# Hybrid pooling and state-space layer with gated feed-forward and RMS norms

A Trainium2 kernel in Tile, and a series of changes to it. Each change is traced through the code, then its result is given.

The kernel loads 592 tokens in five chunks, normalises them, transposes them on TensorE and stores each value as a high and a low F32R part. Each `Unit` splits a weight block the same way, runs three matmuls per 128-row block into PSUM tiles of the tags "mm" (3 banks) and "px" (5 banks), and passes the sums to its post function in `finish`. `run` walks a list of units and plain steps and splits weights two units ahead, most of them through two "wh" and two "wl" slots. The opening is issued in a hand-written order under `tc.manual_schedule()`. There as elsewhere, tracked reads and writes of tiles and the slot counts of each tag order the engines.

## The inputs

The reference program's inputs, by name, type and shape:

~~~text
x_prompt: float32 [1, 512, 1024]
x_sample: float32 [8, 8, 1024]
state_pool: float32 [1, 8, 15, 1024]
state_conv: float32 [1, 8, 3, 3072]
state_ssm: float32 [1, 8, 32, 64, 128]
state_ffn: float32 [1, 8, 2, 5632]
meta_tokens: float32 [16, 1024]
norm1_w: float32 [1, 1024]
w_in: float32 [1, 1024, 8224]
pool_w: float32 [1, 4, 256, 256]
pool_scale: float32 [1, 1024]
w_pool_out: float32 [1, 1024, 1024]
conv_w: float32 [1, 4, 3072]
conv_b: float32 [1, 3072]
dt_bias: float32 [1, 32]
a_log: float32 [1, 32]
d_skip: float32 [1, 32]
ssd_norm_w: float32 [1, 2048]
w_ssd_out: float32 [1, 2048, 1024]
w_o: float32 [1, 1024, 1024]
norm2_w: float32 [1, 1024]
w_up: float32 [1, 1024, 5632]
ffn_conv_w: float32 [1, 3, 5632]
ffn_conv_b: float32 [1, 5632]
w_down: float32 [1, 2816, 1024]
final_norm_w: float32 [1024]
~~~

## The kernel

This version passes the check below. Parts that the changes do not touch are left out, as marked.

~~~python
from contextlib import ExitStack
import concourse.bass as bass
import concourse.tile as tile
from concourse import mybir
from concourse.masks import make_identity
from concourse._compat import with_exitstack
F32 = mybir.dt.float32
F32R = mybir.dt.float32r
AF = mybir.ActivationFunctionType
ALU = mybir.AluOpType
NMETA, NP, NB, NJ = 16, 512, 8, 8
LP = NMETA + NP
NS = NB * NJ
T = LP + NS
A0 = 14
NA = T - A0
NY = T - NMETA
DM = 1024
KD = DM // 128
OFF_Z, OFF_X, OFF_B, OFF_C, OFF_DT, OFF_GA, OFF_GB = 1024, 3072, 5120, 5632, 6144, 6176, 7200
DFF = 2816
NF = DFF // 128
EPS = 1e-6
FULL = ((0, 296), (296, 592))
ALIVE = ((14, 304), (304, 592))
WBUFS = 2
PXB = 5
GHALF = ((0, 288), (288, 576))
CHUNKS = ((0, 128), (128, 128), (256, 128), (384, 128), (512, 80))
# ... lines 30 to 37 left out
):
    nc = tc.nc
    V, S, G, PE, DMA = nc.vector, nc.scalar, nc.gpsimd, nc.tensor, nc.sync
    cp = ctx.enter_context(tc.tile_pool(name="cp", bufs=1))
    wp = ctx.enter_context(tc.tile_pool(name="wp", bufs=1))
    ep = ctx.enter_context(tc.tile_pool(name="ep", bufs=1))
    sp = ctx.enter_context(tc.tile_pool(name="sp", bufs=1))
    pp = ctx.enter_context(tc.tile_pool(name="pp", bufs=1, space=bass.MemoryType.PSUM))
    dp = ctx.enter_context(tc.tile_pool(name="dp", bufs=1, space=bass.MemoryType.DRAM))
    count = [0]
    def nm(s):
        count[0] += 1
        return f"{s}{count[0]}"
    def slot(shape, dt=F32):
        return sp.tile(shape, dt, tag="T", bufs=9, name=nm("t"))
    def big(shape, dt=F32):
        return sp.tile(shape, dt, tag="S", bufs=20, name=nm("s"))
    def ext_tile(w=728):
        return ep.tile([128, w], F32, tag="ext", bufs=3, name=nm("ext"))
    def acc_tile(shape=(128, 620)):
        return ep.tile(list(shape), F32, tag="acc", bufs=3, name=nm("acc"))
    def tmp_tile(shape=(128, 512)):
        return ep.tile(list(shape), F32, tag="tmp", bufs=3, name=nm("tmp"))
    def mm_tile():
        return pp.tile([128, 512], F32, tag="mm", bufs=8 - PXB, name=nm("mm"))
    def px_tile():
        return pp.tile([128, 512], F32, tag="px", bufs=PXB, name=nm("px"))
    def f(ap):
        return ap.bitcast(F32)
    raws = {}
    def load_w(src, k0, kb, cols):
        key = (id(src), k0, kb, cols)
        if key not in raws:
            n = sum(w for _, w in cols)
            wr = wp.tile([128, 2048], F32, tag="wr", bufs=2, name=nm("wr"))[:, :kb * n].rearrange("p (k c) -> p k c", k=kb)
            o = 0
            for c, w in cols:
                DMA.dma_start(
                    out=wr[:, :, o:o + w],
                    in_=src[k0 * 128:(k0 + kb) * 128, c:c + w].rearrange("(k p) c -> p k c", p=128),
                )
                o += w
            if len(raws) == 2:
                del raws[next(iter(raws))]
            raws[key] = wr
        return raws[key]
    def split_w(wr, kb, n, spare=None):
        if n == 32:
            both = big([128, 16, 32], F32R)
            wh, wl = both[:, 0:8, :], both[:, 8:16, :]
        elif spare:
            both = spare([128, 4, 128], F32R)
            wh, wl = both[:, 0:2, :], both[:, 2:4, :]
        else:
            wh = wp.tile([128, 8, 128], F32R, tag="wh", bufs=WBUFS, name=nm("wh"))
            wl = wp.tile([128, 8, 128], F32R, tag="wl", bufs=WBUFS, name=nm("wl"))
        S.activation(wh[:, :kb, :n], wr, AF.Copy)
        V.tensor_tensor(wl[:, :kb, :n], wr, f(wh[:, :kb, :n]), ALU.subtract)
        return wh, wl
    def mm3(o, w, k, m, act, a, b, first, last):
        (wh, wl), (hi, lo) = w, act
        PE.matmul(o, wl[:, k, :m], hi[:, a:b], start=first, stop=False)
        PE.matmul(o, wh[:, k, :m], hi[:, a:b], start=False, stop=False)
        PE.matmul(o, wh[:, k, :m], lo[:, a:b], start=False, stop=last)
    pend, due = [], []
    class Unit:
        def __init__(self, raw, at, kbs, acts, halves, post, n=128):
            self.raw, self.at, self.kbs, self.acts, self.halves, self.post, self.n = raw, at, kbs, acts, halves, post, n
            self.ws, self.k_outer, self.new, self.late, self.spare = None, False, mm_tile, False, big
            self.mate, self.mates = None, False
        def split(self):
            if self.ws is None:
                wr = self.raw() if callable(self.raw) else load_w(*self.raw)
                self.ws, k0 = [], 0
                for kb in self.kbs:
                    w = split_w(wr[:, k0:k0 + kb, self.at:self.at + self.n], kb, self.n, self.spare if kb == 2 else None)
                    self.ws += [(w, k) for k in range(kb)]
                    k0 += kb
                self.pss = []
        def product(self, halves=None, piece=None):
            acts, K = self.acts(), len(self.ws)
            if halves is None:
                halves = self.halves
            if not piece:
                self.pss += [self.new() for _ in halves]
            pss = self.pss[-len(halves):]
            cuts = [1] * K if self.k_outer else self.kbs
            k0 = 0
            if piece is not None:
                k0, cuts = sum(cuts[:piece]), cuts[piece:piece + 1]
            for kb in cuts:
                for (a, b), ps in zip(halves, pss):
                    for k in range(k0, k0 + kb):
                        w, i = self.ws[k]
                        mm3(ps[:self.n, :b - a], w, i, self.n, acts[k], a, b, k == 0, k == K - 1)
                k0 += kb
        def finish(self):
            for fn in due:
                fn()
            due.clear()
            now = pend[:]
            pend.clear()
            if self.late:
                due.append(lambda: self.post(self.pss))
            else:
                self.post(self.pss)
            due[:0] = [fn() for fn in now]
    def run(seq, nxt_units=()):
        units = [x for x in seq if isinstance(x, Unit)] + list(nxt_units)[:2]
        for u in units[:2]:
            u.split()
        i = 2
        for x in seq:
            if isinstance(x, Unit):
                if x.mate:
                    x.product(piece=0)
                    x.mate.product(piece=0)
                    x.product(piece=1)
                elif x.mates:
                    x.product(piece=1)
                else:
                    x.product()
                x.finish()
                if i < len(units):
                    units[i].split()
                i += 1
            else:
                x()
    def weave(units, steps):
        out, done = [], 0
        for i, u in enumerate(units):
            out.append(u)
            upto = (len(steps) * (i + 1)) // len(units)
            out += steps[done:upto]
            done = upto
        return out + steps[done:]
    def pairs(n, dt, new=big):
        return [new([128, 2, T], dt) for _ in range(n // 2)]
    def blk(tiles, k):
        return tiles[k // 2][:, k % 2, :]
    def inv_root(v4, tmp, out):
        S.activation(tmp, v4, AF.Sqrt)
        V.reciprocal(out, tmp)
        V.tensor_tensor(out, out, v4, ALU.mult)
        V.tensor_tensor(out, out, tmp, ALU.add)
        V.reciprocal(out, out)
    def load_x(c):
        xt = slot([128, DM])
        if c == 0:
            DMA.dma_start(out=xt[0:16, :], in_=meta_tokens[:, :])
            DMA.dma_start(out=xt[16:128, :], in_=x_prompt[0, 0:112, :])
        elif c < 4:
            DMA.dma_start(out=xt, in_=x_prompt[0, 128 * c - 16:128 * c + 112, :])
        else:
            DMA.dma_start(out=xt[0:16, :], in_=x_prompt[0, 496:512, :])
            DMA.dma_start(out=xt[16:80, :], in_=x_sample.rearrange("b j d -> (b j) d"))
        return xt
    n1r = slot([1, DM])
    DMA.dma_start(out=n1r, in_=norm1_w[0:1, :])
    xts = [load_x(0)]
    n1b = slot([128, DM])
    xts += [load_x(c) for c in range(1, 5)]
    ident = cp.tile([128, 128], F32, name="ident")
    make_identity(nc, ident)
    ones = cp.tile([128, 128], F32, name="ones")
    V.memset(ones, 1.0)
    eps4 = cp.tile([128, 2], F32, name="eps4")
# ... lines 205 to 207 left out
    nv = cp.tile([128, 3, 8], F32, name="nv")
    POOLED, xin = (2, 4), list(xts)
    def tile_sq(c):
        q = CHUNKS[c][1]
        v, tmp = (nv[:q, i, c:c + 1] for i in range(2))
        S.activation(big([128, DM])[:q, :], xin[c][:q, :], AF.Square, accum_out=v)
        S.activation(tmp, v, AF.Sqrt, scale=0.25 / DM, bias=eps4[:q, 0:1])
    def tile_root(c):
        q = CHUNKS[c][1]
        v, tmp, r = (nv[:q, i, c:c + 1] for i in range(3))
        V.tensor_scalar(v, v, 0.25 / DM, EPS / 4, op0=ALU.mult, op1=ALU.add)
        V.reciprocal(r, tmp)
        V.scalar_tensor_tensor(r, r, v, tmp, op0=ALU.mult, op1=ALU.add)
        V.reciprocal(r, r)
    def tile_weight(c):
        q = CHUNKS[c][1]
        xw = big([128, DM])
        mul = G.tensor_tensor(xw[:q, :], xts[c][:q, :], n1b[:q, :], ALU.mult)
        tc.add_manual_dep(mul.ins, done[1].ins.name,
                          mybir.DependencyInfo(mybir.DependencyClass.Sync, mybir.DependencyReason.DATA),
                          reason="it would hold up VectorE")
        xts[c] = xw
    def tile_norm(c):
        q = CHUNKS[c][1]
        xt, r = xts[c][:q, :], nv[:q, 2, c:c + 1]
        if c in POOLED:
            S.activation(xt, xt, AF.Copy, scale=r)
        else:
            done[c] = V.scalar_tensor_tensor(xt, xt, r, n1b[:q, :], op0=ALU.mult, op1=ALU.mult)
    turned, done = {}, {}
    def tile_turn(c):
        q = CHUNKS[c][1]
        turned[c] = []
        for h in range(4):
            ps = px_tile().rearrange("p (k t) -> p k t", k=4)
            turned[c].append(ps)
            for k in range(2):
                PE.transpose(ps[:, k, :q], xts[c][:q, (2 * h + k) * 128:(2 * h + k + 1) * 128], ident[:q, :q])
    def tile_split(c):
        t0, q = CHUNKS[c]
        for h, ps in enumerate(turned[c]):
            hi, lo = hnh[h][:, :, t0:t0 + q], hnl[h][:, :, t0:t0 + q]
            S.activation(hi, ps[:, 0:2, :q], AF.Copy)
            V.tensor_tensor(lo, ps[:, 0:2, :q], f(hi), ALU.subtract)
    def spread_w():
        for u in range(2):
            ps = mm_tile()
            PE.matmul(ps, ones[0:1, :], n1r[:, 512 * u:512 * u + 512], start=True, stop=True)
            V.tensor_copy(n1b[:, 512 * u:512 * u + 512], ps)
    def warm_up(n):
        ps = mm_tile()
        for _ in range(n):
            PE.matmul(ps[:, 0:128], ones, ones, start=True, stop=True)
    hn = [(blk(hnh, k), blk(hnl, k)) for k in range(KD)]
    def in_units(cols, halves, post, n=128):
        out = []
        for i, c in enumerate(cols):
            if i % 2 == 0:
                two = cols[i:i + 2]
                if len(two) == 2 and two[1] == two[0] + 128:
                    load = ((two[0], 256),)
                else:
                    load = tuple((x, n) for x in two)
            out.append(Unit((w_in_m, 0, KD, load), 128 * (i % 2), [KD], lambda: hn, halves,
                            lambda pss, i=i: post(i, pss), n))
        return out
    def mat_units(src, k0, kbs, wide, acts, halves, post):
        out = []
        for m in range(KD):
            out.append(Unit((src, k0, sum(kbs), ((128 * wide * (m // wide), 128 * wide),)), 128 * (m % wide), kbs,
                            acts, halves, lambda pss, m=m: post(m, pss)))
        return out
    w_in_m, w_po_m, w_so_m, w_o_m, w_up_m, w_dn_m = (w[0] for w in (w_in, w_pool_out, w_ssd_out, w_o, w_up, w_down))
    plT = slot([128, 8, 124])
    prm = cp.tile([128, 8, 4], F32, name="prm")
    scT = cp.tile([128, 24, 29], F32, tag="feat", name="scT")
    rows = []
    def load_params():
        DMA.dma_start(out=o_sp[0, :, 0:7, :], in_=state_pool[0, :, 8:15, :])
        r = big([124, DM])
        DMA.dma_start(out=r[0:120, :], in_=state_pool[0].rearrange("b r c -> (b r) c"))
        DMA.dma_start(out=r[120:121, :], in_=pool_scale[0:1, :])
        DMA.dma_start(out=r[121:122, :], in_=norm2_w[0:1, :])
        DMA.dma_start(out=r[122:124, :], in_=ssd_norm_w[0].rearrange("(r c) -> r c", r=2))
        rows.append(r)
        for q in range(3):
            r = big([29, DM])
            cs = slice(q * DM, (q + 1) * DM)
            DMA.dma_start(out=r[0:24, :], in_=state_conv[0].rearrange("b r c -> (b r) c")[:, cs])
            DMA.dma_start(out=r[24:28, :], in_=conv_w[0, :, cs])
            DMA.dma_start(out=r[28:29, :], in_=conv_b[0:1, cs])
            rows.append(r)
    def params():
        for h in range(2):
            ps = px_tile()[:, :4 * 124].rearrange("p (k r) -> p k r", k=4)
            for k in range(4):
                PE.transpose(ps[:, k, :], rows[0][:, (4 * h + k) * 128:(4 * h + k + 1) * 128], ident[:124, :124])
            S.activation(plT[:, 4 * h:4 * h + 4, :], ps, AF.Copy)
        G.tensor_copy(prm, plT[:, :, 120:124])
        for q in range(3):
            ps = px_tile()[:, :8 * 29].rearrange("p (k r) -> p k r", k=8)
            for k in range(8):
                PE.transpose(ps[:, k, :], rows[1 + q][:, k * 128:(k + 1) * 128], ident[:29, :29])
            S.activation(scT[:, 8 * q:8 * q + 8, :], ps, AF.Copy)
        G.tensor_scalar(scT[:, :, 24:29], scT[:, :, 24:29], 0.5, None, op0=ALU.mult)
    def pscale(k):
        return prm[:, k, 0:1]
    def n2w(k):
        return prm[:, k, 1:2]
    def ssdw(k):
        return prm[:, k % 8, 2 + k // 8:3 + k // 8]
    WD = 224
    TAIL = slice(128, WD)
    hv = cp.tile([32, 2], F32, name="hv")
    al = cp.tile([128, 1], F32, name="al")
    def load_heads():
        for i, src in enumerate((dt_bias, d_skip)):
            DMA.dma_start(out=hv[:, i:i + 1], in_=src[0].rearrange("(h o) -> h o", o=1))
        for c in range(4):
            DMA.dma_start(out=al[32 * c:32 * c + 32, :], in_=a_log[0].rearrange("(h o) -> h o", o=1))
    cumD = dp.tile([4, 32, 128], F32, name="cumD")
    cumDt = dp.tile([32, 96], F32, name="cumDt")
    ecumD = dp.tile([4, 32, 128], F32, name="ecumD")
    ecumDt = dp.tile([32, 96], F32, name="ecumDt")
    TK = cp.tile([128, 3, 160], F32, name="TK")
    ecp = cp.tile([128, 2, 32], F32, name="ecp")
    spr = cp.tile([128, 304], F32, name="spr")
    el = spr[:, 0:160]
    elS = spr[:, 160:288].rearrange("p (b k) -> p b k", b=8)
    Dq = spr[:, 288:304]
    dd = {}
    def dt_post(i, pss):
        wa, wb = slot([128, 4, WD + 1]), slot([128, 4, WD + 1])
        xb, e, s, s2 = (wa[:, i, :WD] for i in range(4))
        G.memset(xb, 0.0)
        G.tensor_scalar(wa[:, 1, WD:WD + 1], al, -1.0, None, op0=ALU.mult)
        p0, p1 = pss
        for c in range(5):
            o = xb[32 * c:32 * c + 32, 0:128] if c < 4 else xb[0:32, TAIL]
            ps = p0[:32, 128 * c:128 * c + 128] if c < 2 else p1[:32, 128 * c - 256:128 * c - 128] if c < 4 else p1[:32, 240:336]
            V.tensor_scalar(o, ps, hv[:, 0:1], None, op0=ALU.add)
        S.activation(e, xb, AF.Abs)
        ea = wa[:, 1, :]
        S.activation(ea, ea, AF.Exp, scale=-1.0)
        dd.update(wa=wa, wb=wb)
    def dt_chain():
        wa, wb = dd["wa"], dd["wb"]
        xb, e, s, s2 = (wa[:, i, :WD] for i in range(4))
        V.tensor_scalar(s, e, 2.0, None, op0=ALU.add)
        V.reciprocal(s, s)
        V.tensor_tensor(s, s, e, ALU.mult)
        V.tensor_tensor(s2, s, s, ALU.mult)
        p = e
        V.tensor_scalar(p, s2, 1.0 / 15, None, op0=ALU.mult)
        for d in (13, 11, 9, 7, 5, 3):
            V.scalar_tensor_tensor(p, p, 1.0 / d, s2, op0=ALU.add, op1=ALU.mult)
        V.scalar_tensor_tensor(p, p, 1.0, s, op0=ALU.add, op1=ALU.mult)
        V.tensor_scalar(xb, xb, 0.0, None, op0=ALU.max)
        dt, da, cum, ecum = (wb[:, i, :WD] for i in range(4))
        V.scalar_tensor_tensor(dt, p, 2.0, xb, op0=ALU.mult, op1=ALU.add)
        V.memset(dt[0:32, 128:144], 0.0)
        V.tensor_scalar(da, dt, wa[:, 1, WD:WD + 1], None, op0=ALU.mult)
        reset = s
        G.memset(reset[0:32, TAIL], 1.0)
# ... lines 372 to 389 left out
        dd.update(dt=dt, cum=cum, ecum=ecum, dtw=dtw)
    def dt_spread():
        dt, cum, ecum, dtw = dd["dt"], dd["cum"], dd["ecum"], dd["dtw"]
        i32 = ident[:32, :32]
# ... lines 394 to 424 left out
    cm = cp.tile([128, 128], F32, name="cm")
    G.memset(cm, 1.0)
    G.affine_select(out=cm, in_=cm, pattern=[[1, 128]], compare_op=ALU.is_ge, fill=0.0, base=0, channel_multiplier=-1)
    tm = cp.tile([96, 96], F32, name="tm")
# ... lines 429 to 432 left out
    bm = cp.tile([96, 4], F32, name="bm")
# ... lines 434 to 441 left out
    SEG = 15 + NJ
    W = 15 + LP + NB * SEG
    def u_post(k, pss, halves=FULL):
        p0, p1 = pss
        ext = ext_tile(W + 1)
        smp = ext[:, 15 + LP:W].rearrange("p (b r) -> p b r", b=NB)
        G.memset(ext[:, 0:15], 0.0)
        G.tensor_copy(smp[:, :, 0:15], plT[:, k, 0:120].rearrange("p (b r) -> p b r", b=NB))
        m = halves[0][1]
        S.activation(ext[:, 15:15 + m], p0[:, :m], AF.Copy)
        S.activation(ext[:, 15 + m:543], p1[:, :LP - m], AF.Copy)
        S.activation(smp[:, :, 15:23], p1[:, LP - m:T - m].rearrange("p (b j) -> p b j", b=NB), AF.Copy)
        G.tensor_copy(un[:, k, 0:15], ext[:, 528:543])
        G.tensor_copy(un[:, k, 15:79].rearrange("p (b j) -> p b j", b=NB), smp[:, :, 15:23])
        if k % 2 == 0:
            dh.extend(pairs(2, F32R))
            dl.extend(pairs(2, F32R))
        g = k // 2
        win = 2 << g
        cur, step = ext, 1
        while step < win:
            nxt = ext_tile(W + 1)
            lo = 2 * step - 1
            V.tensor_tensor(nxt[:, lo:W], cur[:, lo:W], cur[:, lo - step:W - step], ALU.add)
            cur, step = nxt, 2 * step
        d = acc_tile()
        V.scalar_tensor_tensor(d[:, A0:LP], cur[:, 15 + A0:15 + LP], 1.0 / win, ext[:, 15 + A0:15 + LP],
                               op0=ALU.mult, op1=ALU.subtract)
        V.scalar_tensor_tensor(
            d[:, LP:T].rearrange("p (b j) -> p b j", b=NB),
            cur[:, 15 + LP:W].rearrange("p (b r) -> p b r", b=NB)[:, :, 15:23], 1.0 / win, smp[:, :, 15:23],
            op0=ALU.mult, op1=ALU.subtract)
        if win == 16:
            V.scalar_tensor_tensor(d[:, 14:15], cur[:, 29:30], 1.0 / 15, ext[:, 29:30], op0=ALU.mult, op1=ALU.subtract)
        S.activation(blk(dh, k)[:, A0:T], d[:, A0:T], AF.Copy)
        V.tensor_tensor(blk(dl, k)[:, A0:T], d[:, A0:T], f(blk(dh, k)[:, A0:T]), ALU.subtract)
    def u_state():
        urow = slot([79, DM])
        for h in range(2):
            ps = px_tile()
            for k in range(4):
                PE.transpose(ps[:79, 128 * k:128 * k + 128], un[:, 4 * h + k, :], ident)
            S.activation(urow[:, 512 * h:512 * h + 512], ps[:79, :], AF.Copy)
        DMA.dma_start(out=o_pp[0, 0], in_=urow[0:15, :])
        for b in range(NB):
            DMA.dma_start(out=o_sp[0, b, 7:15, :], in_=urow[15 + 8 * b:23 + 8 * b, :])
    def pool_post(m, pss):
        if m % 2 == 0:
            plh.extend(pairs(2, F32R))
            pll.extend(pairs(2, F32R))
        for (a, b), ps in zip(ALIVE, pss):
            hi, lo = blk(plh, m)[:, a:b], blk(pll, m)[:, a:b]
            S.activation(hi, ps[:, :b - a], AF.Copy, scale=pscale(m))
            V.scalar_tensor_tensor(lo, ps[:, :b - a], pscale(m), f(hi), op0=ALU.mult, op1=ALU.subtract)
    pool_m = []
    def pool_load():
        for i in range(2):
            t = slot([128, 2, 2, 256])
            for e in range(2):
                DMA.dma_start(out=t[:, e], in_=pool_w[0, 2 * i + e].rearrange("(k p) c -> p k c", p=128))
            pool_m.append(t)
# ... lines 503 to 510 left out
    mAD = dp.tile([KD, 128, NA], F32, name="mAD")
    gAD = dp.tile([KD, 128, NA], F32, name="gAD")
    tbD = dp.tile([KD, 128, NA], F32, name="tbD")
    def ga_post(m, pss):
        t = acc_tile()
        for (a, b), ps in zip(ALIVE, pss):
            S.activation(t[:, a - A0:b - A0], ps[:, :b - a], AF.Tanh, scale=0.5)
        DMA.dma_start(out=gAD[m], in_=t[:, :NA])
    def a_post(m, pss):
        t = ext_tile()
        DMA.dma_start(out=t[:, :NA], in_=gAD[m])
        for (a, b), ps in zip(ALIVE, pss):
            v = t[:, a - A0:b - A0]
            V.scalar_tensor_tensor(v, v, 1.0, ps[:, :b - a], op0=ALU.add, op1=ALU.mult)
        DMA.dma_start(out=mAD[m], in_=t[:, :NA])
    def gb_post(m, pss):
        t = acc_tile()
        for (a, b), ps in zip(ALIVE, pss):
            S.activation(t[:, a - A0:b - A0], ps[:, :b - a], AF.Tanh, scale=0.5)
        DMA.dma_start(out=tbD[m], in_=t[:, :NA])
    ncv = []
    xs, bcs = [], []
    def rows_at(dst, R, K, n, kb):
        k0 = kb - kb % n
        m = min(n, K - k0)
        return dst[:, R * k0 + kb - k0:R * (k0 + m):m].rearrange("p (i r) -> p i r", i=9)
    def conv_unit(kb, pss, dst):
        p0, p1 = pss
        ext = ext_tile()
# ... lines 540 to 561 left out
    def conv_post(g, i, pss):
        if i == 0:
            bcs.append(big([128, 2, T]))
        if i == 2:
            xs.extend(pairs(4, F32))
        kb = (16 + g, 20 + g, 4 * g, 4 * g + 1, 4 * g + 2, 4 * g + 3)[i]
        conv_unit(kb, pss, bcs[g][:, i, :] if i < 2 else blk(xs, 4 * g + i - 2))
    def conv_units(g):
        cols = [OFF_B + 128 * g, OFF_C + 128 * g] + [OFF_X + 128 * (4 * g + i) for i in range(4)]
        return in_units(cols, FULL, lambda i, pss: conv_post(g, i, pss))
    def rows_out(src, R, K, n, outs):
        for i, k0 in enumerate(range(0, K, n)):
            m = min(n, K - k0)
            if i % 4 == 0:
                ps, rw = px_tile(), slot([R * n, 4, 128])
            cs = slice(128 * (i % 4), 128 * (i % 4) + 128)
            PE.transpose(ps[:R * m, cs], src[:, R * k0:R * (k0 + m)], ident)
            S.activation(rw[:R * m, i % 4], ps[:R * m, cs], AF.Copy)
            for r0, r, out in outs:
                DMA.dma_start(out=out[:, 128 * k0:128 * (k0 + m)].rearrange("r (k c) -> r k c", c=128),
                              in_=rw[r0 * m:(r0 + r) * m, i % 4])
    def conv_states():
        rows_out(ncv[0], 27, 24, 4, ((0, 3, o_pc[0, 0]), (3, 24, o_sc[0].rearrange("b r c -> (b r) c"))))
    def rows_of(state, b, hs):
        return state[0, b, hs].rearrange("h p n -> (h p) n").rearrange("(j q) n -> q j n", q=128)
    def ssd_steps(g):
        hs = slice(8 * g, 8 * g + 8)
        st = {}
        def bt(i):
            return bcs[g][:, i, :]
        def x_(j):
            return blk(xs, 4 * g + j)
        def x2_(i):
            return xs[2 * g + i]
        def begin():
            st["hT"] = cp.tile([128, 512], F32, tag="hT", bufs=2, name=nm("hT"))
        def local(c):
            t0, q = (LP - 32, 96) if c == 4 else CHUNKS[c]
            ts_ = slice(t0, t0 + q)
            B, C = bt(0), bt(1)
# ... lines 602 to 616 left out
            xb = ep.tile([96, 640], F32, tag="xb", bufs=1, name=nm("xb")) if c == 4 else xp[:, 512:1152]
# ... lines 618 to 639 left out
        def decays(c):
            nt = 16 if c == 4 else 128
            ecb = slot([128, 4, 128])
            src = (ecumDt[hs, 16:32] if c == 4 else ecumD[c, hs, :]).rearrange("(j e) t -> e j t", e=2)
            for e_ in range(2):
                DMA.dma_start(out=ecb[64 * e_:64 * e_ + 64, :, :nt], in_=src[e_:e_ + 1].to_broadcast([64, 4, nt]))
            return ecb
        def carry(c):
# ... lines 648 to 655 left out
            if c == 4:
                Bq = ep.tile([96, 128], F32, tag="b3", bufs=1, name=nm("b3"))
# ... lines 658 to 687 left out
        def sample_in(u):
            if u == 0:
                Cp = ep.tile([128, NB, 32], F32, tag="Cp", bufs=1, name=nm("Cp"))
# ... lines 691 to 695 left out
            for b in range(4):
                mm = PE.matmul(psI[32 * b:32 * b + 32, :], st["Cp"][:, 4 * u + b, :], hS[b // 2][:, b % 2, :], start=True, stop=True)
                tc.add_manual_dep(mm.ins, st["turned"].ins.name,
# ... lines 699 to 709 left out
        def sample_x(u):
            xb = st[4][2][32 + 32 * u:64 + 32 * u, :]
            XB = slot([96, 2, 512], F32R)
# ... lines 713 to 715 left out
            b3 = ep.tile([96, 128], F32R, tag="b3", bufs=1, name=nm("b3"))
# ... lines 717 to 735 left out
        def end():
            psH = px_tile()
            for j in range(4):
                PE.transpose(psH[:, 128 * j:128 * j + 128], st["hT"][:, 128 * j:128 * j + 128], ident)
            hO = tmp_tile()
            S.activation(hO, psH, AF.Copy)
            DMA.dma_start(out=rows_of(o_ph, 0, hs), in_=hO.rearrange("q (j n) -> q j n", j=4))
        def go(fn, *a):
            return lambda: fn(*a)
        def ahead(c):
            st["e", c] = decays(c)
# ... lines 747 to 758 left out
    def rnorm(sq, n, use):
# ... lines 760 to 762 left out
        w = ep.tile([116, 3, 8], F32, tag="rn", bufs=1, name=nm("rn"))
# ... lines 764 to 766 left out
        def spread():
            pa, pb = px_tile(), px_tile()
            for c in range(5):
                o = pb[:, 0:116] if c == 4 else pa[:, 116 * c:116 * c + 116]
                PE.transpose(o, r[:, c:c + 1].to_broadcast([116, 128]), ident[:116, :116])
            use(pa[:, 0:464], 0, 464)
            use(pb[:, 2:116], 464, NA)
        return spread
    sums = {}
    def square_sum(key, src):
        if key not in sums:
            sums[key] = ep.tile([128, NA], F32, tag="sqs", bufs=1, name=nm("sqs"))
            S.activation(sums[key], src, AF.Square)
        else:
            t = acc_tile()
            S.activation(t[:, :NA], src, AF.Square)
            G.tensor_tensor(sums[key], sums[key], t[:, :NA], ALU.add)
    yn = []
    def z_post(k, pss):
        v = blk(xs, k)
        t = acc_tile()
        for (a, b), ps in zip(ALIVE, pss):
            w = t[:, a - A0:b - A0]
            S.activation(w, ps[:, :b - a], AF.Tanh, scale=0.5)
            V.scalar_tensor_tensor(w, w, 1.0, ps[:, :b - a], op0=ALU.add, op1=ALU.mult)
        V.scalar_tensor_tensor(v[:, A0:T], t[:, :NA], 0.5, v[:, A0:T], op0=ALU.mult, op1=ALU.mult)
        square_sum(k // 4, v[:, A0:T])
        if k % 4 == 3:
            pend.append(lambda: y_norm(k // 4))
    def y_norm(g):
        def use(r, a, b):
            for i in range(4 * g, 4 * g + 4):
                w = blk(xs, i)[:, A0 + a:A0 + b]
                V.scalar_tensor_tensor(w, w, ssdw(i), r, op0=ALU.mult, op1=ALU.mult)
        return rnorm(sums[g], 512, use)
    def y_split(g):
        yh, yl = pairs(4, F32R), pairs(4, F32R, slot)
        for i in range(4):
            w = blk(xs, 4 * g + i)[:, A0:T]
            hi, lo = blk(yh, i)[:, A0:T], blk(yl, i)[:, A0:T]
            S.activation(hi, w, AF.Copy)
            V.tensor_tensor(lo, w, f(hi), ALU.subtract)
            yn.append((blk(yh, i), blk(yl, i)))
    EARLY = ((0, 256), (256, 592))
    WARM = 6
    dt_unit = in_units([OFF_DT], EARLY, dt_post, 32)[0]
    u_units = in_units([128 * i for i in range(8)], FULL, u_post)
    for u in u_units[0:2]:
        u.raw = w_in_m, 0, KD, ((u.raw[3][0][0] + u.at, 128),)
        u.at = 0
    u_units[0].post = lambda pss: u_post(0, pss, EARLY)
    G_ = [conv_units(g) for g in range(4)]
    a_units = mat_units(w_po_m, 0, [8], 2, lambda: [(blk(plh, k), blk(pll, k)) for k in range(KD)], ALIVE, a_post)
    ga = in_units([OFF_GA + 128 * i for i in range(8)], ALIVE, ga_post)
    gb = in_units([OFF_GB + 128 * i for i in range(8)], ALIVE, gb_post)
    z = in_units([OFF_Z + 128 * i for i in range(16)], ALIVE, z_post)
    u_units[1].post = lambda pss: u_post(1, pss, EARLY)
    first = [dt_unit, u_units[0], u_units[1]]
    with tc.manual_schedule():
        warm_up(3)
        spread_w()
        warm_up(WARM)
        tile_sq(0)
        tile_root(0)
        tile_norm(0)
        tile_sq(1)
        tile_turn(0)
        warm_up(3)
        tile_root(1)
        tile_norm(1)
        tile_weight(2)
        tile_split(0)
        tile_sq(2)
        tile_turn(1)
        warm_up(3)
        first[0].split()
        tile_split(1)
        tile_root(2)
        tile_norm(2)
        tile_weight(4)
        for u in first:
            u.new = mm_tile
        first[0].product(EARLY[0:1])
        first[1].split()
        tile_sq(3)
        load_heads()
        tile_turn(2)
        first[1].product(EARLY[0:1])
        tile_root(3)
        tile_split(2)
        tile_norm(3)
        load_params()
        first[2].split()
        tile_turn(3)
        tile_sq(4)
        tile_root(4)
        first[2].product(EARLY[0:1])
        tile_norm(4)
        tile_split(3)
        tile_turn(4)
        tile_split(4)
        for u in first:
            u.new = px_tile
        first[0].product(EARLY[1:2])
        first[1].product(EARLY[1:2])
        u_units[2].split()
        first[2].product(EARLY[1:2])
    dt_unit.finish()
    params()
    u_units[0].finish()
    u_units[1].finish()
    def mix(a, b):
        out = sorted([((i + 0.5) / len(a), 0, x) for i, x in enumerate(a)] + [((i + 0.5) / len(b), 1, x) for i, x in enumerate(b)],
                     key=lambda t: t[:2])
        return [x for _, _, x in out]
    seq = u_units[2:3] + [dt_chain] + u_units[3:5] + [dt_spread] + u_units[5:6] + [pool_load] + u_units[6:] + G_[0][:2] + [u_state] + mix(ga, pool_units) + G_[0][2:]
    seq += weave(a_units + G_[1], ssd_steps(0))
    seq += weave(mix(G_[2], z[0:4]), ssd_steps(1))
    seq += weave(mix(G_[3], z[4:8]), ssd_steps(2))
    seq += weave([*gb[:2], *z[8:12], *gb[2:5]], ssd_steps(3))
    seq += [lambda: conv_states(), z[12], z[13], lambda: y_split(0), z[14], lambda: y_split(1), z[15], lambda: y_split(2),
            gb[5], gb[6], gb[7], lambda: y_split(3)]
    mh, ml = [], []
    def merge_post(m, pss):
        if m % 2 == 0:
            mh.extend(pairs(2, F32R))
            ml.extend(pairs(2, F32R))
        mA, tb = ext_tile(), acc_tile()
        DMA.dma_start(out=mA[:, :NA], in_=mAD[m])
        DMA.dma_start(out=tb[:, :NA], in_=tbD[m])
        for (a, b), ps in zip(ALIVE, pss):
            v = tb[:, a - A0:b - A0]
            hi, lo = blk(mh, m)[:, a:b], blk(ml, m)[:, a:b]
            V.scalar_tensor_tensor(v, v, 1.0, ps[:, :b - a], op0=ALU.add, op1=ALU.mult)
            V.tensor_tensor(v, v, mA[:, a - A0:b - A0], ALU.add)
            S.activation(hi, v, AF.Copy)
            V.tensor_tensor(lo, v, f(hi), ALU.subtract)
    ffT = cp.tile([128, 44, 20], F32, tag="feat", name="ffT")
    def ff_params():
        for q in range(6):
            n = min(8, 44 - 8 * q)
            rows = big([20, DM])
            cs = slice(q * DM, q * DM + 128 * n)
            DMA.dma_start(out=rows[0:16, :128 * n], in_=state_ffn[0].rearrange("b r c -> (b r) c")[:, cs])
            DMA.dma_start(out=rows[16:19, :128 * n], in_=ffn_conv_w[0, :, cs])
            DMA.dma_start(out=rows[19:20, :128 * n], in_=ffn_conv_b[0:1, cs])
            ps = px_tile()[:, :160].rearrange("p (k r) -> p k r", k=8)
            for k in range(n):
                PE.transpose(ps[:, k, :], rows[:, 128 * k:128 * k + 128], ident[:20, :20])
            S.activation(ffT[:, 8 * q:8 * q + n, :], ps[:, :n, :], AF.Copy)
        G.tensor_scalar(ffT[:, 0:NF, 16:20], ffT[:, 0:NF, 16:20], 0.5, None, op0=ALU.mult)
    merge = mat_units(w_so_m, 0, [8, 8], 1, lambda: yn, ALIVE, merge_post)
    run(seq, merge)
    x2 = pairs(KD, F32, slot)
    x2h, x2l, xr = [], [], []
    xTs = []
    def x_turn(m):
        xT = acc_tile()
        pa, pb = px_tile(), px_tile()
        for c, (t0, q) in enumerate(CHUNKS):
            o = pb[:, :q] if c == 4 else pa[:, t0:t0 + q]
            PE.transpose(o, xr[c][:q, 128 * m:128 * m + 128], ident[:q, :q])
        S.activation(xT[:, 0:512], pa, AF.Copy)
        S.activation(xT[:, 512:592], pb[:, :80], AF.Copy)
        xTs.append(xT)
# ... lines 932 to 949 left out
    def x2_norm():
        return rnorm(sums["n2"], DM, lambda r, a, b: S.activation(rs2[:, a:b], r, AF.Copy))
    nff, rs2 = slot([128, 18 * 44]), slot([128, NA])
    LF = LP - A0
    WF = LF + 8 * NB
    H0 = ALIVE[0][1] - A0
    def ffn_conv(kb, pss):
        ext = ext_tile()
        smp = ext[:, LF:LF + 80].rearrange("p (b r) -> p b r", b=NB)
# ... lines 959 to 971 left out
        return ext, acc, w
    def parts(ap):
        return ap[:, 0:NP], ap[:, 514:594].rearrange("p (b r) -> p b r", b=NB)[:, :, 0:8]
    gates = {}
    gh, gl = [], []
    def gate_post(j, pss):
        ext, acc, w = ffn_conv(j, pss)
        S.activation(ext[:, 0:w], acc[:, 0:w], AF.Tanh)
        V.scalar_tensor_tensor(ext[:, 0:w], ext[:, 0:w], 1.0, acc[:, 0:w], op0=ALU.add, op1=ALU.mult)
        gates[j] = ext
# ... lines 982 to 994 left out
    def ff_units(j0, nj):
        out = []
        for j in range(j0, j0 + nj):
            for o, post in ((0, gate_post), (NF, val_post)):
                c = 128 * (o + j - j % 2)
                out.append(Unit((w_up_m, 0, KD, ((c, 256),)), 128 * (j % 2), [KD], lambda: x2s, ALIVE,
                                lambda pss, j=j, post=post: post(j, pss)))
        return out
    def ff_states():
        rows_out(nff, 18, 44, 7, ((0, 2, o_pf[0, 0]), (2, 16, o_sf[0].rearrange("b r c -> (b r) c"))))
    fwb, yts = [], {}
    ssq = cp.tile([128, 5, 8], F32, name="ssq")
    G.memset(ssq, 1.0)
    LAST = ((0, 320), (320, 576))
    TILES = (((0, 128), (128, 128), (256, 64)), ((320, 128), (448, 128)))
    def down_post(m, halves, pss):
        v = blk(x2, m)
        for (a, b), ps in zip(halves, pss):
            o = v[:, NMETA + a:NMETA + b]
            V.tensor_tensor(o, o, ps[:, :b - a], ALU.add)
    def out_begin():
        fwb.append(big([128, DM]))
        DMA.dma_start(out=fwb[0], in_=final_norm_w.unsqueeze(0).to_broadcast([128, DM]))
    def out_block(h, m):
        v = blk(x2, m)
        ms = slice(128 * m, 128 * m + 128)
        if m == 0:
            yts[h] = [big([128, DM]) for _ in TILES[h]]
        for i, (t, n) in enumerate(TILES[h]):
            ps = px_tile()[:n, :128]
            PE.transpose(ps, v[:, NMETA + t:NMETA + t + n], ident)
            junk = tmp_tile()
            S.activation(junk[:n, :128], ps, AF.Square, accum_out=ssq[:n, 3 * h + i, m:m + 1])
            V.tensor_tensor(yts[h][i][:n, ms], ps, fwb[0][:n, ms], ALU.mult)
    rf = cp.tile([128, 3, 8], F32, name="rf")
    def out_half(h):
        cs = slice(3 * h, 3 * h + len(TILES[h]))
        v, tmp, r = (rf[:, i, cs] for i in range(3))
        V.tensor_reduce(v, ssq[:, cs, :], axis=mybir.AxisListType.X, op=ALU.add)
        V.tensor_scalar(v, v, 0.25 / DM, EPS / 4, op0=ALU.mult, op1=ALU.add)
        inv_root(v, tmp, r)
        for i, (t, n) in enumerate(TILES[h]):
            r = rf[:n, 2, 3 * h + i:3 * h + i + 1]
            for u in range(2):
                y = yts[h][i][:n, 512 * u:512 * u + 512]
                if i == 1:
                    S.activation(y, y, AF.Copy, scale=r)
                else:
                    V.tensor_scalar(y, y, r, None, op0=ALU.mult)
            y = yts[h][i]
            q = min(n, NP - t)
            if q > 0:
                DMA.dma_start(out=o_yp[0, t:t + q, :], in_=y[:q, :])
            if q < n:
                DMA.dma_start(out=o_ys.rearrange("b j d -> (b j) d"), in_=y[q:n, :])
    def down_units(j0, kbs, halves):
        return mat_units(w_dn_m, j0, kbs, 1, lambda: [(blk(gh, j0 + k), blk(gl, j0 + k)) for k in range(sum(kbs))], halves,
                         lambda m, pss: down_post(m, halves, pss))
    up = ff_units(0, 12)
    x_turn(0)
    run(o_units, up)
    x2s += [(blk(x2h, k), blk(x2l, k)) for k in range(KD)]
    pend.append(x2_norm)
    up[0].late, up[1].new, up[0].k_outer = True, px_tile, True
    down0 = down_units(0, [6, 6], GHALF)
    last = down_units(12, [8, 2], LAST)
    last[0].mate, last[1].mates, last[1].new = last[1], True, px_tile
    seq = up + down0 + ff_units(12, 10) + [out_begin, last[0]]
    for m in range(1, 6):
        seq += [last[m], *([ff_states] if m == 2 else []), lambda m=m: out_block(0, m - 1), lambda m=m: out_block(1, m - 1)]
    run(seq, last[6:])
    S.activation(eps4[:, 1:2], ssq[:, 0, 0:1], AF.Sqrt)
    last[7].split()
    for h in range(2):
        for m in (6, 7):
            u = last[m]
            u.product(LAST[h:h + 1])
            down_post(m, LAST[h:h + 1], u.pss[h:])
            if m == 7:
                out_block(h, 6)
                out_block(h, 7)
                out_half(h)
            elif h == 0:
                out_block(0, 5)
                out_block(1, 5)
_INS = ['x_prompt', 'x_sample', 'state_pool', 'state_conv', 'state_ssm', 'state_ffn', 'meta_tokens', 'norm1_w', 'w_in',
        'pool_w', 'pool_scale', 'w_pool_out', 'conv_w', 'conv_b', 'dt_bias', 'a_log', 'd_skip', 'ssd_norm_w', 'w_ssd_out',
        'w_o', 'norm2_w', 'w_up', 'ffn_conv_w', 'ffn_conv_b', 'w_down', 'final_norm_w']
_OUTS = [(1, 512, 1024), (8, 8, 1024), (1, 1, 15, 1024), (1, 1, 3, 3072), (1, 1, 32, 64, 128), (1, 1, 2, 5632),
         (1, 8, 15, 1024), (1, 8, 3, 3072), (1, 8, 32, 64, 128), (1, 8, 2, 5632)]
def kernel(**inputs):
    import numpy as _np
    import concourse.bacc as _bacc
    from concourse.bass_utils import run_bass_kernel_spmd as _run
    nc = _bacc.Bacc("TRN2", target_bir_lowering=False, num_devices=1)
    arrays, args = {}, []
    for name in _INS:
        a = _np.ascontiguousarray(inputs[name])
        arrays[f"in_{name}_dram"] = a
        args.append(nc.dram_tensor(f"in_{name}_dram", a.shape, mybir.dt.from_np(a.dtype), kind="ExternalInput").ap())
    for i, shape in enumerate(_OUTS):
        args.append(nc.dram_tensor(f"out_{i}_dram", shape, F32, kind="ExternalOutput").ap())
    with tile.TileContext(nc) as tc:
        hybrid_step(tc, *args)
    r = _run(nc, [arrays], core_ids=[0])
    return tuple(r.results[0][f"out_{i}_dram"] for i in range(len(_OUTS)))
~~~

## The check

Each version is built for the chip and then run in the instruction-level simulator with its race detector on. The run must end, and the outputs must be finite and agree with the reference within bounds. A version can fail by a data race (a PSUM bank conflict among them), a semaphore race, a deadlock, NaN or inf, wrong values, a read of memory that it has not written, or a refusal by the build. The simulator fills memory that was never written with NaN and refuses most reads of bytes that still belong to an earlier tile. Tile gives a tile its slot at its first write; tiles of one tag take their slots in the order in which the code first writes them, while other ready work may be reordered; a deadlock over slots is found when the kernel is built.

## Change 1, to the kernel above

~~~diff
--- before.py
+++ after.py
@@ -222,10 +222,7 @@
     def tile_weight(c):
         q = CHUNKS[c][1]
         xw = big([128, DM])
-        mul = G.tensor_tensor(xw[:q, :], xts[c][:q, :], n1b[:q, :], ALU.mult)
-        tc.add_manual_dep(mul.ins, done[1].ins.name,
-                          mybir.DependencyInfo(mybir.DependencyClass.Sync, mybir.DependencyReason.DATA),
-                          reason="it would hold up VectorE")
+        G.tensor_tensor(xw[:q, :], xts[c][:q, :], n1b[:q, :], ALU.mult)
         xts[c] = xw
     def tile_norm(c):
         q = CHUNKS[c][1]
~~~

The change removes the manual dependency that made each GpSimd multiply in `tile_weight` wait for the VectorE instruction recorded in `done[1]`. Two things are to be checked: whether that multiply is still ordered after the writes of `xts[c]` and `n1b` that it reads, and whether the "S" slot that `xw` takes is released by its earlier tile before the multiply writes it.

The multiply reads `xts[c][:q, :]`, which the DMAs of `load_x(c)` write, and `n1b[:q, :]`, which the two `V.tensor_copy` calls of `spread_w` write. Both writers stand earlier in the code, and each tracked read of a tile makes the GpSimd instruction wait for them. `done[1]` is the VectorE instruction of `tile_norm(1)`: it reads `n1b` and writes `xts[1]`, while the multiplies run for c = 2 and c = 4. The only bytes the two share are in `n1b`, which both only read, so the removed edge ordered no data. `tile_norm(2)` and `tile_norm(4)` read the new `xw` on ScalarE, and that read is tracked too.

The tag "S" has 20 slots. Ahead of `xw` for c = 2 stand the `big` tiles of `tile_sq(0)` and `tile_sq(1)`, so it is the third. Ahead of c = 4 stand three squares, one `xw`, the `both` tile of `first[0].split()` and the eight tiles of `hnh` and `hnl`, 13 even if all eight use "S". It is at most the fourteenth, so neither multiply has to wait for a slot that an earlier tile holds.

Verdict: it passes the check.

Result: the version passed the check.

## Change 2, on top of change 1

~~~diff
--- before.py
+++ after.py
@@ -82,10 +82,7 @@
             raws[key] = wr
         return raws[key]
     def split_w(wr, kb, n, spare=None):
-        if n == 32:
-            both = big([128, 16, 32], F32R)
-            wh, wl = both[:, 0:8, :], both[:, 8:16, :]
-        elif spare:
+        if spare:
             both = spare([128, 4, 128], F32R)
             wh, wl = both[:, 0:2, :], both[:, 2:4, :]
         else:
@@ -230,8 +227,8 @@
         if c in POOLED:
             S.activation(xt, xt, AF.Copy, scale=r)
         else:
-            done[c] = V.scalar_tensor_tensor(xt, xt, r, n1b[:q, :], op0=ALU.mult, op1=ALU.mult)
-    turned, done = {}, {}
+            V.scalar_tensor_tensor(xt, xt, r, n1b[:q, :], op0=ALU.mult, op1=ALU.mult)
+    turned = {}
     def tile_turn(c):
         q = CHUNKS[c][1]
         turned[c] = []
@@ -316,12 +313,11 @@
     WD = 224
     TAIL = slice(128, WD)
     hv = cp.tile([32, 2], F32, name="hv")
+    for i, src in enumerate((dt_bias, d_skip)):
+        DMA.dma_start(out=hv[:, i:i + 1], in_=src[0].rearrange("(h o) -> h o", o=1))
     al = cp.tile([128, 1], F32, name="al")
-    def load_heads():
-        for i, src in enumerate((dt_bias, d_skip)):
-            DMA.dma_start(out=hv[:, i:i + 1], in_=src[0].rearrange("(h o) -> h o", o=1))
-        for c in range(4):
-            DMA.dma_start(out=al[32 * c:32 * c + 32, :], in_=a_log[0].rearrange("(h o) -> h o", o=1))
+    for c in range(4):
+        DMA.dma_start(out=al[32 * c:32 * c + 32, :], in_=a_log[0].rearrange("(h o) -> h o", o=1))
     cumD = dp.tile([4, 32, 128], F32, name="cumD")
     cumDt = dp.tile([32, 96], F32, name="cumDt")
     ecumD = dp.tile([4, 32, 128], F32, name="ecumD")
@@ -817,8 +813,7 @@
     ga = in_units([OFF_GA + 128 * i for i in range(8)], ALIVE, ga_post)
     gb = in_units([OFF_GB + 128 * i for i in range(8)], ALIVE, gb_post)
     z = in_units([OFF_Z + 128 * i for i in range(16)], ALIVE, z_post)
-    u_units[1].post = lambda pss: u_post(1, pss, EARLY)
-    first = [dt_unit, u_units[0], u_units[1]]
+    first = [dt_unit, u_units[0]]
     with tc.manual_schedule():
         warm_up(3)
         spread_w()
@@ -828,55 +823,46 @@
         tile_norm(0)
         tile_sq(1)
         tile_turn(0)
-        warm_up(3)
+        tile_weight(2)
         tile_root(1)
         tile_norm(1)
-        tile_weight(2)
+        tile_sq(2)
         tile_split(0)
-        tile_sq(2)
         tile_turn(1)
-        warm_up(3)
+        tile_root(2)
+        tile_sq(3)
         first[0].split()
         tile_split(1)
-        tile_root(2)
         tile_norm(2)
         tile_weight(4)
-        for u in first:
-            u.new = mm_tile
+        tile_root(3)
+        first[0].new = first[1].new = mm_tile
         first[0].product(EARLY[0:1])
+        tile_turn(2)
         first[1].split()
-        tile_sq(3)
-        load_heads()
-        tile_turn(2)
+        load_params()
+        tile_norm(3)
+        tile_sq(4)
+        tile_split(2)
+        tile_turn(3)
         first[1].product(EARLY[0:1])
-        tile_root(3)
-        tile_split(2)
-        tile_norm(3)
-        load_params()
-        first[2].split()
-        tile_turn(3)
-        tile_sq(4)
         tile_root(4)
-        first[2].product(EARLY[0:1])
+        tile_split(3)
         tile_norm(4)
-        tile_split(3)
         tile_turn(4)
         tile_split(4)
-        for u in first:
-            u.new = px_tile
+        first[0].new = first[1].new = px_tile
         first[0].product(EARLY[1:2])
+        u_units[1].split()
         first[1].product(EARLY[1:2])
-        u_units[2].split()
-        first[2].product(EARLY[1:2])
     dt_unit.finish()
     params()
     u_units[0].finish()
-    u_units[1].finish()
     def mix(a, b):
         out = sorted([((i + 0.5) / len(a), 0, x) for i, x in enumerate(a)] + [((i + 0.5) / len(b), 1, x) for i, x in enumerate(b)],
                      key=lambda t: t[:2])
         return [x for _, _, x in out]
-    seq = u_units[2:3] + [dt_chain] + u_units[3:5] + [dt_spread] + u_units[5:6] + [pool_load] + u_units[6:] + G_[0][:2] + [u_state] + mix(ga, pool_units) + G_[0][2:]
+    seq = u_units[1:2] + [dt_chain] + u_units[2:5] + [dt_spread] + u_units[5:6] + [pool_load] + u_units[6:] + G_[0][:2] + [u_state] + mix(ga, pool_units) + G_[0][2:]
     seq += weave(a_units + G_[1], ssd_steps(0))
     seq += weave(mix(G_[2], z[0:4]), ssd_steps(1))
     seq += weave(mix(G_[3], z[4:8]), ssd_steps(2))
~~~

The change drops the `n == 32` branch and `done`, loads `hv` and `al` earlier, reorders the manually scheduled opening, and moves `u_units[1]` from `first` into `seq`. Two things are to be checked: whether the two `wh`/`wl` slots are released in time for the three splits in that block, and whether each "px" and "mm" tile there is read before the issue order needs its bank again.

`WBUFS` is 2, and the block splits `dt_unit`, `u_units[0]` and `u_units[1]`, all now through "wh" and "wl". The third split needs the pair of `dt_unit`, whose last readers are the matmuls of `first[0].product(EARLY[1:2])`, the line before it that issues work. Those matmuls wait for `tile_split(4)`, which is already ahead on ScalarE and VectorE. The next TensorE work, `first[1].product(EARLY[1:2])`, reads the pair of `u_units[0]`, so no circle closes.

Each `tile_turn` takes four of five "px" banks, and every `tile_split(c)` stands before `tile_turn(c + 1)`. After `tile_split(4)` the two products take two banks. "mm" has three: two warm-up tiles without a reader, two `spread_w` tiles read by `V.tensor_copy`, then one tile per first half, two held to the end.

`tile_split(0)` and `tile_split(1)` fill columns 0 to 255 before `EARLY[0:1]` reads them. `dt_post` and `u_post` read the four held tiles after the block, `hv` and `al` are loaded before it, and `run` multiplies and finishes `u_units[1]`.

Verdict: it passes the check.

Result: the version passed the check.

## Change 3, on top of change 2

~~~diff
--- before.py
+++ after.py
@@ -1058,8 +1058,9 @@
                 out_block(h, 7)
                 out_half(h)
             elif h == 0:
-                out_block(0, 5)
-                out_block(1, 5)
+                for k in (4, 5):
+                    out_block(0, k)
+                    out_block(1, k)
 _INS = ['x_prompt', 'x_sample', 'state_pool', 'state_conv', 'state_ssm', 'state_ffn', 'meta_tokens', 'norm1_w', 'w_in',
         'pool_w', 'pool_scale', 'w_pool_out', 'conv_w', 'conv_b', 'dt_bias', 'a_log', 'd_skip', 'ssd_norm_w', 'w_ssd_out',
         'w_o', 'norm2_w', 'w_up', 'ffn_conv_w', 'ffn_conv_b', 'w_down', 'final_norm_w']
~~~

The change makes the final loop call `out_block` for block 4 as well as block 5, after `last[6]` is added for the first half. Two things are to be checked: whether a second `accum_out` write leaves the same sums in column 4 of `ssq`, and whether the repeated writes of `yts` hold finished block 4 values of `x2` and precede the reads in `out_half`.

Column 4 of `ssq` gets its first sums from `out_block(0, m - 1)` and `out_block(1, m - 1)` at m = 5, and the new calls issue the same `AF.Square` with the same `accum_out` element. The Trainium skill's page "ScalarE activation tables" says that results are added along the free dimension into the engine's accumulator. The `ssq` element is only where that sum is written. `G.memset(ssq, 1.0)` fits this: `out_half` adds eight columns as plain block sums, with no 1.0 taken off. The second write therefore stores the same sums again.

Block 4 of `x2` receives its last addition in the `down_post` of `last[4]`, which `run` issues before the final loop. The `down_post` calls of that loop write blocks 6 and 7. The repeat thus transposes finished values and writes the same products into `yts`, which is allocated only at `m == 0`. It runs at h = 0, m = 6, while `out_half(0)` and `out_half(1)`, which scale `yts` in place, come at m = 7, so no scaled row is overwritten. Its five "px" tiles are each read inside `out_block`, which releases their banks.

Verdict: it passes the check.

Result: the version passed the check.

## Change 4, to the kernel above

~~~diff
--- before.py
+++ after.py
@@ -874,7 +874,6 @@
     dt_unit.finish()
     params()
     u_units[0].finish()
-    u_units[1].finish()
     def mix(a, b):
         out = sorted([((i + 0.5) / len(a), 0, x) for i, x in enumerate(a)] + [((i + 0.5) / len(b), 1, x) for i, x in enumerate(b)],
                      key=lambda t: t[:2])
~~~

The change removes the call `u_units[1].finish()` after the manually scheduled block, leaving that unit's products in place. Two things are to be checked: whether block 1 of `un`, `dh` and `dl` is written before `u_state` and the pool units read it, and whether the "mm" and "px" tiles in `u_units[1].pss` are released for later tiles of those tags.

`un[:, k, 0:15]` and `un[:, k, 15:79]` are written by two `G.tensor_copy` calls in `u_post`. For k = 1 that function is the post of `u_units[1]`, and a post is called from `finish`. `run` finishes the units in `seq`, whose pooling part begins at `u_units[2:3]`, so `u_post(1, pss, EARLY)` never executes. The tile `un` still has its slot through `u_post(0, pss, EARLY)`, so block 1 is bytes of a live tile that the tile's own code never fills.

`u_state` transposes blocks 0 to 3 into its first "px" tile. At k = 1 it writes `ps[:79, 128:256]` from `un[:, 1, :]`, and the simulator holds NaN in memory that was never written. Block 1 of `dh` and `dl` is missing as well, but `u_state` stands ahead of `mix(ga, pool_units)` in `seq`, so the transpose meets the gap first.

The "mm" and "px" tiles of `u_units[1]` have matmuls as their last accesses, 24 per half, and are released after them, as the unread tile of `warm_up` is. No bank is stuck; the NaN stands in the "px" tile that `u_state` copies to `urow`.

Verdict: it produces NaN or inf.

Result: the version produced NaN or inf.

~~~text
NonfiniteError: px171_1244 has 10033 nan elements, 24.8046875%
~~~

## Change 5, on top of change 2

~~~diff
--- before.py
+++ after.py
@@ -82,7 +82,10 @@
             raws[key] = wr
         return raws[key]
     def split_w(wr, kb, n, spare=None):
-        if spare:
+        if n == 32:
+            both = big([128, 16, 32], F32R)
+            wh, wl = both[:, 0:8, :], both[:, 8:16, :]
+        elif spare:
             both = spare([128, 4, 128], F32R)
             wh, wl = both[:, 0:2, :], both[:, 2:4, :]
         else:
~~~

The change gives `split_w` a branch for `n == 32` that places both weight parts of `dt_unit` in one `big` tile instead of `wh` and `wl` tiles. Two things are to be checked: whether an "S" slot is free for `both` at its place in the manual order, and whether its two eight-block views are disjoint and match the indices `mm3` uses.

The tag "S" has 20 slots. Before `first[0].split()` the order issues `tile_sq` for chunks 0 to 3 (four tiles), `tile_weight(2)` (one) and `tile_split(0)`, which first writes `hnh` and `hnl`, four tiles each. Counting all eight as "S" makes 13, so `both` is the fourteenth. After it come `tile_weight(4)`, the four rows of `load_params()` and `tile_sq(4)`, which brings the count to 20. No "S" tile of the block has to wait for another. `both` needs 16 × 32 = 512 floats per partition, and the slot is sized for tiles of 2 × 592.

`wh` is `both[:, 0:8, :]` and `wl` is `both[:, 8:16, :]`, so the activation and the subtraction write separate blocks. `dt_unit` has `kbs` of `[KD]`, so k runs from 0 to 7, and n = 32. `mm3` reads `wh[:, k, :m]` in blocks 0 to 7 and `wl[:, k, :m]` in blocks 8 to 15, with m = 32 covering the full width. Both products of `dt_unit` find exactly the parts that `split_w` wrote.

Verdict: it passes the check.

Result: the version passed the check.
